# A change to a kernel

A Trainium2 kernel in Tile. Each change is traced through the code before it is run; then its result is given, and at the end why.

## The inputs

From the reference program:

~~~python
D_MODEL = 1024
BATCH = 1
SEQ = 1024
DEPTH = 2
HEAD_DIM = 64
ROT_DIM = HEAD_DIM // 4
ROPE_THETA = 500000.0
BLOCK = 128
NORM_EPS = 1e-6
RWKV_HEADS = 6
RWKV_WIDTH = RWKV_HEADS * HEAD_DIM
DECAY_RANK = 64
ICL_RANK = 64
GN_EPS = 64e-5
DECAY_SCALE = math.exp(-0.5)
DSA_HEADS = 4
DSA_WIDTH = DSA_HEADS * HEAD_DIM
IDX_HEADS = 8
IDX_DIM = 32
IDX_ROT_DIM = IDX_DIM // 4
DSA_TOPK = 256
DIL_WINDOWS = (128, 512, 2048)
DIL_RATES = (1, 4, 16)
DIL_GROUPS = 3
DIL_HEADS_PER_GROUP = 2
DIL_HEADS = DIL_GROUPS * DIL_HEADS_PER_GROUP
DIL_WIDTH = DIL_HEADS * HEAD_DIM
MIX_WIDTH = RWKV_WIDTH + DSA_WIDTH + DIL_WIDTH
PLE_DIM = 256
RWKV_COLS = (RWKV_WIDTH, RWKV_WIDTH, RWKV_WIDTH, RWKV_WIDTH, DECAY_RANK, ICL_RANK)
RWKV_IN_WIDTH = 4 * RWKV_WIDTH + DECAY_RANK + ICL_RANK
DSA_COLS = (DSA_WIDTH, HEAD_DIM, HEAD_DIM, IDX_HEADS * IDX_DIM, IDX_DIM, IDX_HEADS, DSA_WIDTH)
DSA_IN_WIDTH = 2 * DSA_WIDTH + 2 * HEAD_DIM + IDX_HEADS * IDX_DIM + IDX_DIM + IDX_HEADS
def setup_inputs(seed: int = 0) -> dict:
    key = jax.random.key(seed)
    ks = jax.random.split(key, 20)
    f32 = jnp.float32
    nrm = lambda kk, shape, scale: scale * jax.random.normal(kk, shape, f32)
    L = DEPTH
    return {
        'x': nrm(ks[0], (BATCH, SEQ, D_MODEL), 1.0),
        'p': nrm(ks[1], (DEPTH, BATCH, SEQ, PLE_DIM), 1.0),
        'norm_g': 1.0 + nrm(ks[2], (L, D_MODEL), 0.05),
        'w_in': nrm(ks[3], (L, D_MODEL, IN_COLS), D_MODEL ** -0.5),
        'tshift_mu': jax.random.uniform(ks[4], (L, RWKV_IN_WIDTH), f32),
        'rwkv_w0': jax.random.uniform(ks[5], (L, RWKV_WIDTH), f32, -6.0, 1.0),
        'rwkv_w_up': nrm(ks[6], (L, DECAY_RANK, RWKV_WIDTH), DECAY_RANK ** -0.5),
        'rwkv_a0': nrm(ks[7], (L, RWKV_WIDTH), 0.5),
        'rwkv_a_up': nrm(ks[8], (L, ICL_RANK, RWKV_WIDTH), ICL_RANK ** -0.5),
        'rwkv_k_k': 0.85 + nrm(ks[9], (L, RWKV_WIDTH), 0.05),
        'rwkv_k_a': 1.0 + nrm(ks[10], (L, RWKV_WIDTH), 0.05),
        'rwkv_r_k': nrm(ks[11], (L, RWKV_HEADS, HEAD_DIM), 0.1),
        'rwkv_ln_g': 1.0 + nrm(ks[12], (L, RWKV_WIDTH), 0.05),
        'rwkv_ln_b': nrm(ks[13], (L, RWKV_WIDTH), 0.01),
        'w_out': nrm(ks[14], (L, MIX_WIDTH, D_MODEL), 0.5 * MIX_WIDTH ** -0.5),
        'ple_norm_g': 1.0 + nrm(ks[15], (L, D_MODEL), 0.05),
        'ple_w_gate': nrm(ks[16], (L, D_MODEL, D_MODEL), D_MODEL ** -0.5),
        'ple_w_proj': nrm(ks[17], (L, PLE_DIM, D_MODEL), 0.5 * PLE_DIM ** -0.5),
        'final_norm_g': 1.0 + nrm(ks[18], (D_MODEL,), 0.05),
    }
def setup_inputs(seed=0):
    import zlib
    import numpy as np
    out = dict(_drawn_inputs(seed))
    spreads = {}
    factors = {'rwkv_w_up': 5.729,
     'rwkv_k_k': 18.848,
     'rwkv_k_a': 5.14,
     'rwkv_ln_g': 5.996,
     'rwkv_ln_b': 28.68,
     'ple_norm_g': 7.76}
    for name, (base, spread) in spreads.items():
        noise = np.random.default_rng([zlib.crc32(name.encode()), seed]).standard_normal(out[name].shape)
        drawn = base * np.exp(spread * noise) if base else spread * noise
        out[name] = __import__('jax').numpy.asarray(drawn.astype(out[name].dtype))
    for name, factor in factors.items():
        out[name] = (out[name] * factor).astype(out[name].dtype)
    return out
~~~

## The kernel

This version passes the check below. Parts that the changes do not touch are left out, as marked.

~~~python
import math
from contextlib import ExitStack, contextmanager
import numpy as np
import concourse.bass as bass
import concourse.tile as tile
from concourse import mybir
from concourse._compat import with_exitstack
F32 = mybir.dt.float32
F32R = mybir.dt.float32r
BF = mybir.dt.bfloat16
I32 = mybir.dt.int32
AF = mybir.ActivationFunctionType
OP = mybir.AluOpType
AX = mybir.AxisListType
PSUM = bass.MemoryType.PSUM
DRAM = bass.MemoryType.DRAM
SEQ = 1024
D = 1024
DEPTH = 2
NT = SEQ // 128
RATES = (1, 4, 8)
THETA = 500000.0
GN_EPS = 64e-5
# ... lines 24 to 29 stand in the diff
    j = np.arange(SEQ)
    return (j % n) * rate + j // n
def _const_layout():
    parts = []
    def add(name, arr):
        a = np.zeros((128, arr.shape[1]), np.float32)
        a[:arr.shape[0]] = arr
        parts.append((name, a))
    p = np.arange(128)
    add("ident", np.eye(128))
    def rope(order, half):
        inv = (THETA ** (-np.arange(half) / half)).astype(np.float32)
        ang = order.astype(np.float32)[:, None] * inv[None]
        c, s = np.cos(ang.astype(np.float64)), np.sin(ang.astype(np.float64))
        lay = lambda t: t.reshape(NT, 128, 2 * half).transpose(1, 0, 2).reshape(128, -1)
        return lay(np.concatenate([c, c], 1)), lay(np.concatenate([-s, s], 1))
    for g, r in enumerate(RATES):
# ... lines 47 to 49 left out
    c, s = rope(np.arange(SEQ), 4)
    add("ic", c)
    add("is", s)
    k = np.arange(128)
    own = k[None] <= p[:, None]
    add("m_prev", np.where(k[None] >= p[:, None], 0, NEG))
    add("m_own", np.where(own, 0, NEG))
    add("m_two", np.where(own & (k[None] % 2 == p[:, None] % 2), 0, NEG))
    add("m_idx", np.where(own, 0, FLOOR))
    s, t = (p % 64)[:, None], np.arange(64)[None]
    add("gmask", np.concatenate([s < t, s <= t], 1))
    add("bones", (p[:, None] // 64 == np.arange(2)[None]))
# ... lines 62 to 68 stand in the diff
        off += a.shape[1]
    return lay, np.concatenate([a for _, a in parts], 1).astype(np.float32)
LAYOUT, CONSTS = _const_layout()
@with_exitstack
def tile_kernel(ctx, tc, x, p, norm_g, w_in, tshift_mu, rwkv_w0, rwkv_w_up, rwkv_a0, rwkv_a_up, rwkv_k_k,
                rwkv_k_a, rwkv_r_k, rwkv_ln_g, rwkv_ln_b, w_out, ple_norm_g, ple_w_gate, ple_w_proj,
                final_norm_g, consts, out, dbg=None, depth=DEPTH, stop=None):
    nc = tc.nc
# ... lines 77 to 84 stand in the diff
    SP.dma_start(cst, consts)
    def C(name):
        o, n = LAYOUT[name]
        return cst[:, o:o + n]
    ident = C("ident")
    mhalf = cp.tile([128, 1], F32, name="mhalf")
    POOL.memset(mhalf, -0.5)
    def bank(tag, bufs, shape=None, name=None):
        return ps.tile(shape or [128, 512], F32, tag=tag, bufs=bufs, name=name or tag)
# ... lines 94 to 111 stand in the diff
        ACT.copy(H, src)
        DVE.tensor_tensor(L, src, H.bitcast(F32), OP.subtract)
    def rstd_of(dst, ss, scale, eps):
        POOL.tensor_scalar(dst, ss, scale, eps, OP.mult, OP.add)
        POOL.tensor_tensor(dst, dst, mhalf.to_broadcast(list(dst.shape)), OP.pow)
    PRM = {}
    _n = 0
    for nm, cnt in (("mu", 13), ("w0", 3), ("a0", 3), ("kk", 3), ("ka", 3), ("rk", 3), ("lg", 3), ("lb", 3)):
        PRM[nm] = (_n, cnt)
        _n += cnt
    def params(i):
        rows = cp.tile([_n, 128], F32, name="prows")
        srcs = dict(mu=tshift_mu[i], w0=rwkv_w0[i], a0=rwkv_a0[i], kk=rwkv_k_k[i], ka=rwkv_k_a[i],
                    rk=rwkv_r_k[i].rearrange("h d -> (h d)"), lg=rwkv_ln_g[i], lb=rwkv_ln_b[i])
        for nm, (o, cnt) in PRM.items():
            SP.dma_start(rows[o:o + cnt], srcs[nm].rearrange("(a b) -> a b", b=128))
        t = pst()
        PE.transpose(t[:, :_n], rows, ident[:_n, :_n])
        prm = cp.tile([128, 64], F32, name="prm")
        DVE.tensor_copy(prm[:, :_n], t[:, :_n])
        col = {nm: prm[:, o:o + cnt] for nm, (o, cnt) in PRM.items()}
# ... lines 133 to 137 left out
        DVE.tensor_scalar(col["c1"], col["ka"], -0.5, 1.0, OP.mult, OP.add)
        for nm in ("w0", "a0", "kk", "ka"):
            DVE.tensor_scalar(col[nm], col[nm], 0.5, None, OP.mult)
        return col
    yT = dp.tile([D, SEQ], F32, name="yT")
# ... lines 143 to 145 left out
    zr = dp.tile([1664, SEQ], F32, name="zr")
# ... lines 147 to 149 left out
        junk = np_.tile([128, D], BF, name="th", bufs=1)
        ss = np_.tile([128, 2], F32, name="ss", bufs=4)
        ACT.activation(junk, xt, AF.Square, accum_out=ss[:, 0:1])
# ... lines 153 to 160 left out
    def wload(wp, W, cols, rows=D):
# ... lines 162 to 183 left out
    def rope(wk, z, cs, sn, half):
        h = z.shape[2]
        cs = cs.rearrange("p (t o r) -> p t o r", t=NT, o=1)
        sn = sn.rearrange("p (t o r) -> p t o r", t=NT, o=1)
        bc = [128, NT, h, half]
        tmp = wk.tile([128, NT * 4 * 16], F32, name="th")[:, :NT * h * 2 * half]
        tmp = tmp.rearrange("p (t h r) -> p t h r", t=NT, h=h)
# ... lines 191 to 229 left out
        z = dz.tile([128, NT, 256], F32, name="zt", bufs=2)
# ... lines 231 to 239 left out
        z = dz.tile([128, NT, 256], F32, name="zt", bufs=2)
# ... lines 241 to 258 left out
        for nm in ("qS", "kS", "ikS", "iq", "v", "iw"):
# ... lines 260 to 302 left out
                junk = da.tile([128, SEQ], BF, name="bias")
# ... lines 304 to 319 left out
    def dsa_mask(ds, da, d):
# ... lines 321 to 329 left out
        for qb in range(2, NT):
# ... lines 331 to 338 left out
            bias = da.tile([128, SEQ], BF, name="bias")
# ... lines 340 to 348 left out
    def silu2(pool, g):
        n = g.shape[2]
        for t in range(0, NT, 512 // n):
            gg = g[:, t:t + 512 // n]
            th = pool.tile([128, 512 // n, n], F32, name="th")
            ACT.activation(th, gg, AF.Tanh, scale=0.5)
            DVE.scalar_tensor_tensor(gg, th, 1.0, gg, OP.add, OP.mult)
    def dsa_attend(i, da, d):
        qS, kS, v = d["qS"], d["kS"], d["v"]
        for qb in range(NT):
            n = (qb + 1) * 128
            qc = slice(qb * 128, n)
            bias = da.tile([128, SEQ], BF, name="bias", bufs=2)[:, :n]
            SP.dma_start(bias, biasd[qb])
            sg = da.tile([128, 256], F32, name="sg", bufs=2)
            SP.dma_start(sg, sgd[qc])
            st = da.tile([128, 4, 4], F32, name="st", bufs=2)
            o = pso()
            for h in range(4):
                b = psa().rearrange("p a b -> p (a b)")
                for c0 in range(0, n, 512):
                    kc = slice(c0, min(n, c0 + 512))
                    PE.matmul(b[:, kc], qS[:, h, qc], kS[:, 0, kc], start=True, stop=False)
                    PE.matmul(b[:, kc], qS[:64, h, qc], kS[:64, 1, kc], start=False, stop=True)
                pr = da.tile([128, SEQ], F32, name="pr", bufs=2)
                DVE.tensor_tensor_reduce(pr[:, :n], b[:, :n], bias, 1.0, FLOOR, OP.add, OP.max,
                                         accum_out=st[:, 0, h:h + 1])
                POOL.tensor_scalar(st[:, 1, h:h + 1], st[:, 0, h:h + 1], -0.125, None, OP.mult)
                ACT.activation(pr[:, :n], pr[:, :n], AF.Exp, bias=st[:, 1, h:h + 1], scale=0.125,
                               accum_out=st[:, 2, h:h + 1])
                for k0 in range(0, qb + 1, 4):
                    m = min(4, qb + 1 - k0)
                    t = psta()
                    for k in range(m):
                        PE.transpose(t[:, k * 128:(k + 1) * 128], pr[:, (k0 + k) * 128:(k0 + k + 1) * 128], ident)
                    pT = da.tile([128, 512], F32, name="pT", bufs=2)
                    ACT.copy(pT[:, :m * 128], t[:, :m * 128])
                    for k in range(m):
                        PE.matmul(o[:, h * 64:(h + 1) * 64], pT[:, k * 128:(k + 1) * 128], v[:, k0 + k],
# ... lines 388 to 394 stand in the diff
            DVE.tensor_tensor(y, y, sg, OP.mult)
# ... lines 396 to 402 stand in the diff
    def residues(T, rate):
        names = "abcd"[:len(T.shape) - 1]
        lhs = " ".join(names)
        return T.rearrange(f"{lhs} (i r) -> {lhs} r i", r=rate)
    def group_order(rate):
# ... lines 408 to 419 left out
    def dil_group(i, gi, wp, dl, HT, LT, g):
# ... lines 421 to 439 left out
        g["O", gi] = O = dl.tile([128, NT, 128], F32, name=f"O{gi}")
        for tt in range(NT):
# ... lines 442 to 444 left out
            lo = 0 if prev else 128
            kc = slice(tt * 128 - 128 + lo, tt * 128 + 128)
            om, _ = LAYOUT["m_prev"]
            mask = cst[:, om + lo:om + 256] if gi < 2 else C("m_two")
            b = psa()
            pr = dl.tile([128, 2, 256], F32, name="d2", bufs=3)
            nm = dl.tile([128, 2], F32, name="nm", bufs=2)
# ... lines 452 to 475 left out
    def dil_join(dl, g):
# ... lines 477 to 484 left out
        tmp = dl.tile([128, NT, 2], F32, name="jt")
# ... lines 486 to 489 left out
        ACT.activation(e, e, AF.Exp, scale=0.125)
# ... lines 491 to 497 left out
        for gi in range(3):
# ... lines 499 to 505 left out
            O = g["O", gi].rearrange("p t (h e) -> p t h e", h=2)
# ... lines 507 to 510 left out
            for j in range(2):
# ... lines 512 to 516 left out
                else:
                    ACT.copy(yv[:, j * 512 // n:(j + 1) * 512 // n], t.rearrange("p (r i) -> p r i", i=n))
            SP.dma_start(yT[(5 + gi) * 128:(6 + gi) * 128], y)
    def rwkv_z(i, wp, rz, HT, LT, col):
        for f2 in range(0, 13, 2):
            m = min(2, 13 - f2)
            w = wload(wp, w_in[i], [(RW + f2 * 128, m * 128)])
            for e in range(m):
                f = f2 + e
                fc = slice(e * 128, e * 128 + 128)
                z = rz.tile([128, SEQ], F32, name="q4", bufs=3)
                last = rz.tile([128, 1], F32, name="last", bufs=2)
                mu, mu1 = col["mu"][:, f:f + 1], col["mu1"][:, f:f + 1]
                for j in range(2):
                    c = slice(j * 512, j * 512 + 512)
                    b = psz()
                    mm3(b, [((w[k][0][:, fc], w[k][1][:, fc]), (HT[:, k, c], LT[:, k, c])) for k in range(8)])
                    ACT.activation(z[:, c], b, AF.Copy, scale=mu1)
                    DVE.scalar_tensor_tensor(z[:, j * 512 + 1:j * 512 + 512], b[:, :511], mu,
                                             z[:, j * 512 + 1:j * 512 + 512], OP.mult, OP.add)
                    if j == 0:
                        DVE.tensor_scalar(last, b[:, 511:512], mu, None, OP.mult)
                    else:
# ... lines 540 to 718 stand in the diff
        hrow = lambda h: slice(h % 2 * 64, h % 2 * 64 + 64)
        hcol = lambda h: slice(h * 64, h * 64 + 64)
        for c in range(4):
            e, cp_ = c % 2, c // 2
            s0, s1 = S
            br = slice(64 - 64 * e, 128 - 64 * e)
            sp = rk.tile([128, 3, 64], F32, name="sp", bufs=2)
            for h in range(2):
                POOL.tensor_tensor(sp[hrow(h)], s0[hrow(h), :, hrow(h)],
                                   PC[hrow(h), :, c:c + 1].to_broadcast([64, 3, 64]), OP.mult)
            b = psz()
            for pr in range(3):
                for h in (2 * pr, 2 * pr + 1):
                    PE.matmul(b[br, hcol(h)], G[:, e, cp_, h, :64], SV[:, cp_, e, hcol(h)], start=True, stop=False)
                    PE.matmul(b[br, hcol(h)], AR[:, pr, c, :64], s0[:, pr, hrow(h)], start=False, stop=True)
            rs = rk.tile([128, 384], F32, name="rs", bufs=2)
            ACT.copy(rs[br], b[br, :384])
            b = psz()
# ... lines 737 to 750 stand in the diff
                PE.matmul(o, s0[:, h // 2, hrow(h)], AR[:, h // 2, c, 64:], start=False, stop=True)
            ACT.copy(Y[:, :, c * 64:c * 64 + 64], b[:, :192].rearrange("p (r t) -> p r t", r=3))
# ... lines 753 to 773 stand in the diff
            yt = tw.tile([128, 8, 128], F32, name="hn", bufs=2)
            SP.dma_start(yt, yT[:, tk].rearrange("(k p) t -> p k t", p=128))
            split(HT[:, :, tk], LT[:, :, tk], yt)
        xb = tw.tile([128, NT, D], F32, name="xb")
        for tt in range(NT):
            SP.dma_start(xb[:, tt], src[tt * 128:tt * 128 + 128])
        gb = tw.tile([128, D], F32, name="gb")
        SP.dma_start(gb, ple_norm_g[i:i + 1].to_broadcast([128, D]))
        pH = tw.tile([128, 2, SEQ], F32R, name="pH")
        pL = tw.tile([128, 2, SEQ], F32R, name="pL")
        for n in range(4):
            cc = slice(n * 256, n * 256 + 256)
            w = wload(wp, w_out[i], [(n * 256, 256)])
            for tp in range(0, NT, 2):
                b = psz()
# ... lines 789 to 793 left out
                if n == 2:
                    for tt in (tp, tp + 1):
# ... lines 796 to 800 left out
                        tk = slice(tt * 128, tt * 128 + 128)
                        split(pH[:, :, tk], pL[:, :, tk], t[:, :256].rearrange("p (k t) -> p k t", k=2))
                if n == 3:
                    for tt in (tp, tp + 1):
                        norm_tile(tw, xb[:, tt], gb, HT, LT, slice(tt * 128, tt * 128 + 128))
        for n in range(4):
            cc = slice(n * 256, n * 256 + 256)
            wq = wload(wp, ple_w_proj[i], [(n * 256, 256)], rows=256)
            w = wload(wp, ple_w_gate[i], [(n * 256, 256)])
            for tp in range(0, NT, 2):
# ... lines 811 to 814 left out
                b = psz()
# ... lines 816 to 818 left out
                th = tw.tile([128, 512], F32, name="tg", bufs=2)
                ACT.activation(th, b, AF.Tanh, scale=0.5)
                DVE.scalar_tensor_tensor(th, th, 1.0, bp, OP.add, OP.mult)
                xx = xb[:, tp:tp + 2, cc]
                DVE.scalar_tensor_tensor(xx, th.rearrange("p (e c) -> p e c", e=2), 0.5, xx, OP.mult, OP.add)
# ... lines 824 to 829 stand in the diff
            e = min(gens, key=lambda e: (e[2] + 0.5) / e[1])
            e[2] += 1
            try:
                next(e[0])
                yield
            except StopIteration:
                gens.remove(e)
    def seq(*gens):
        for g in gens:
            yield from g
    def trace(g):
        for _ in g:
# ... lines 842 to 856 stand in the diff
                if i == 0:
                    tiles = ((tt, None) for tt in range(NT))
                else:
                    tiles = tail(i - 1, HT, LT, tw, wp, x if i == 1 else xres)
                for tt, xt in tiles:
                    tk = slice(tt * 128, tt * 128 + 128)
                    if xt is None:
                        xt = tw.tile([128, D], F32, name="xt", bufs=4)
                        SP.dma_start(xt, x[tk])
                    elif i < depth:
                        SP.dma_start(xres[tk], xt)
                    if i < depth:
                        norm_tile(tw, xt, gb, HT, LT, tk)
                        continue
                    junk = tw.tile([128, D], BF, name="th", bufs=1)
                    ss = tw.tile([128, 2], F32, name="ss", bufs=4)
                    ACT.activation(junk, xt, AF.Square, accum_out=ss[:, 0:1])
                    rstd_of(ss[:, 1:2], ss[:, 0:1], 1.0 / D, 1e-6)
                    DVE.scalar_tensor_tensor(xt, xt, ss[:, 1:2], gb, OP.mult, OP.mult)
                    SP.dma_start(out[tk], xt)
            if i == depth:
                return
            with psum_phase(2):
                col = params(i)
# ... lines 881 to 891 stand in the diff
                SP.dma_start(sgd.rearrange("(t p) c -> p t c", p=128), sg)
                trace(merge((zs, 13 + 3 * 10), (seq(dsa_select(sp_, zp, d), dsa_mask(ds, zp, d)), 31 + 6)))
                dil_join(zp, g)
# ... lines 895 to 902 stand in the diff
            S = [rk.tile([128, 3, 128], F32, name=f"S{j}") for j in range(2)]
# ... lines 904 to 913 stand in the diff
            return
_INS = ["x", "p", "norm_g", "w_in", "tshift_mu", "rwkv_w0", "rwkv_w_up", "rwkv_a0", "rwkv_a_up", "rwkv_k_k",
        "rwkv_k_a", "rwkv_r_k", "rwkv_ln_g", "rwkv_ln_b", "w_out", "ple_norm_g", "ple_w_gate", "ple_w_proj",
        "final_norm_g"]
def kernel(**inputs):
    import concourse.bacc as bacc
    from concourse.bass_utils import run_bass_kernel_spmd
    nc = bacc.Bacc("TRN2", target_bir_lowering=False, num_devices=1)
    arrays, args = {}, []
    for name in _INS + ["consts"]:
        a = np.ascontiguousarray(CONSTS if name == "consts" else inputs[name])
# ... lines 925 to 931 stand in the diff
~~~

## The check

Each version is built for the chip and then run in the instruction-level simulator with its race detector on. The run must end, and the outputs must be finite and agree with the reference within bounds. A version can fail by a data race, a semaphore race, a deadlock, NaN or inf, wrong values, a read of memory that it has not written, or a refusal by the build. The simulator fills memory that was never written with NaN and refuses most reads of bytes that still belong to an earlier tile. Tile gives a tile its slot at its first write; tiles of one tag take their slots in the order in which the code first writes them, while other ready work may be reordered; a deadlock over slots is found when the kernel is built.

## Change 1, to the kernel above

~~~diff
--- before.py
+++ after.py
@@ -24,6 +24,7 @@
 DECAY = math.exp(-0.5)
 NEG = -1e30
 FLOOR = -3e38
+SPLIT = 6
 RW, DS, DL = 0, 1664, 2600
 def _token_order(rate):
     n = SEQ // rate
@@ -62,7 +63,7 @@
     same = p[:, None] // 64 == k[None] // 64
     add("bsum", same)
     add("cmat", np.eye(128) - same / 64.0)
-    add("reset", np.repeat((np.arange(512) % 64 > 0)[None], 128, 0))
+    add("reset", np.repeat((np.arange(768) % 64 > 0)[None], 128, 0))
     off, lay = 0, {}
     for name, a in parts:
         lay[name] = (off, a.shape[1])
@@ -77,8 +78,8 @@
     PE, ACT, DVE, POOL, SP = nc.tensor, nc.scalar, nc.vector, nc.gpsimd, nc.sync
     dbg = dbg or (lambda name, ap: None)
     x, out = x[0], out[0]
-    cp = ctx.enter_context(tc.tile_pool(name="cp", bufs=1))
-    ps = ctx.enter_context(tc.tile_pool(name="ps", bufs=1, space=PSUM))
+    cp = ctx.enter_context(tc.tile_pool(name="cp", bufs=1, reuse_waits="tile"))
+    ps = ctx.enter_context(tc.tile_pool(name="ps", bufs=1, space=PSUM, reuse_waits="tile"))
     ph = [None, 0]
     dp = ctx.enter_context(tc.tile_pool(name="dp", bufs=1, space=DRAM))
     cst = cp.tile([128, CONSTS.shape[1]], F32, name="cst")
@@ -94,18 +95,16 @@
     def psz():
         return bank("z", 2)
     def pst():
-        return ph[0].tile([128, 512], F32, name="t", bufs=ph[1])
+        return ph[0].tile([128, 512], F32, name="t", bufs=2)
     def psta():
         return ph[0].tile([128, 512], F32, name="ta", bufs=1)
     @contextmanager
     def psum_phase(wide):
-        with tc.tile_pool(name="ph", bufs=1, space=PSUM) as pool:
+        with tc.tile_pool(name="ph", bufs=1, space=PSUM, reuse_waits="tile") as pool:
             ph[:] = pool, wide
             yield
     def psa():
         return ph[0].tile([128, 2, 512], F32, name="a", bufs=ph[1])
-    def psr():
-        return ph[0].tile([128, 512], F32, name="r", bufs=1)
     def pso():
         return ph[0].tile([128, 512], F32, name="o", bufs=1)
     def split(H, L, src):
@@ -388,7 +387,7 @@
                                   start=k0 + k == 0, stop=k0 + k == qb)
                 yield
             DVE.reciprocal(st[:, 3], st[:, 2])
-            y = da.tile([128, 256], F32, name="y", bufs=2)
+            y = da.tile([128, 256], F32, name="y")
             DVE.scalar_tensor_tensor(y.rearrange("p (h e) -> p h e", h=4), o[:, :256].rearrange("p (h e) -> p h e", h=4),
                                      0.5, st[:, 3].rearrange("p (h o) -> p h o", o=1).to_broadcast([128, 4, 64]),
                                      OP.mult, OP.mult)
@@ -396,7 +395,7 @@
             t = psta()
             for j in range(2):
                 PE.transpose(t[:, j * 128:(j + 1) * 128], y[:, j * 128:(j + 1) * 128], ident)
-            yt = da.tile([128, 256], F32, name="yt", bufs=2)
+            yt = da.tile([128, 256], F32, name="yt")
             ACT.copy(yt, t[:, :256])
             SP.dma_start(yT[3 * 128:5 * 128, qc].rearrange("(j p) t -> p j t", p=128),
                          yt.rearrange("p (j t) -> p j t", j=2))
@@ -540,179 +539,189 @@
                         POOL.tensor_tensor(z[:, 512:513], z[:, 512:513], last, OP.add)
                 SP.dma_start(zr[f * 128:f * 128 + 128], z)
                 yield
-    def rwkv_prep(i, hf, rk, R, col, lora):
-        tc0 = hf * 256
+    def rwkv_prep(hf, rk, R, col, lora):
+        tk = slice(hf * 256, hf * 256 + 256)
+        PC = R["PC"] = rk.tile([128, 3, 4], F32, name="PC", bufs=3)
+        AR = R["AR"] = rk.tile([128, 3, 4, 128], F32, name="AR", bufs=2)
+        BK = R["BK"] = rk.tile([128, 3, 2, 256], F32, name="BK")
+        t2 = R["t2"] = rk.tile([128, 3, 256], F32, name="t2", bufs=3)
+        wide = lambda: rk.tile([128, 3, 256], F32, name="w2", bufs=6)
+        one = lambda nm, pr: col[nm][:, pr:pr + 1]
+        ch = lambda t: t.rearrange("p r (c s) -> p r c s", s=64)
+        wa = rk.tile([128, 256], F32, name="wa")
+        SP.dma_start(wa, zr[1536:1664, tk])
+        k, r, v = (rk.tile([128, 3, 256], F32, name="z" + nm) for nm in "krv")
+        R["v"] = v
+        for j, t in ((1, k), (0, r), (2, v)):
+            SP.dma_start(t, zr[j * 384:j * 384 + 384, tk].rearrange("(r p) t -> p r t", p=128))
+        ACT.activation(wa[:64], wa[:64], AF.Tanh)
+        def product(lhsT, rhs, use):
+            t = pst(), pst()
+            for pr in range(3):
+                o = t[pr // 2][:, pr % 2 * 256:pr % 2 * 256 + 256]
+                PE.matmul(o, lhsT(pr), rhs(pr), start=True, stop=True)
+            for pr in range(3):
+                use(pr, t[pr // 2][:, pr % 2 * 256:pr % 2 * 256 + 256])
+        fc = lambda pr: slice(pr * 128, pr * 128 + 128)
+        x1, ta, cum, P, iP = wide(), wide(), wide(), wide(), wide()
+        product(lambda pr: lora[:64, fc(pr)], lambda pr: wa[:64],
+                lambda pr, b: ACT.activation(x1[:, pr], b, AF.Tanh, scale=0.5, bias=one("w0", pr)))
+        DVE.tensor_scalar(x1, x1, 1.0, None, OP.add)
+        fl = lambda t: t.rearrange("p r t -> p (r t)")
+        DVE.tensor_tensor_scan(fl(cum), C("reset"), fl(x1), 0.0, OP.mult, OP.add)
+        yield
+        product(lambda pr: lora[64:, fc(pr)], lambda pr: wa[64:],
+                lambda pr, b: ACT.activation(ta[:, pr], b, AF.Tanh, scale=0.5, bias=one("a0", pr)))
+        sq = wide()
+        for pr in range(3):
+            ACT.activation(sq[:, pr], k[:, pr], AF.Square, scale=one("kk", pr))
+        inv = headsum_rstd(rk, sq, 4.0, 1e-24, OP.max)
+        ACT.activation(P, cum, AF.Exp, scale=-0.5 * DECAY)
+        ACT.activation(iP, cum, AF.Exp, scale=0.5 * DECAY)
+        POOL.tensor_copy(PC, ch(P)[:, :, :, 63])
+        yield
+        ke, kh = wide(), wide()
+        for pr in range(3):
+            DVE.tensor_scalar(ke[:, pr], ta[:, pr], one("ka", pr), one("c1", pr), OP.mult, OP.add)
+        DVE.tensor_tensor(ke, ke, k, OP.mult)
+        for pr in range(3):
+            DVE.scalar_tensor_tensor(kh[:, pr], k[:, pr], one("kk", pr), inv(pr), OP.mult, OP.mult)
+        yield
+        DVE.scalar_tensor_tensor(AR[:, :, :, 1:64], ch(kh)[:, :, :, 1:], -2.0, ch(P)[:, :, :, :63], OP.mult, OP.mult)
+        POOL.tensor_scalar(AR[:, :, :, 0], ch(kh)[:, :, :, 0], -2.0, None, OP.mult)
+        DVE.tensor_tensor(AR[:, :, :, 64:], ch(r), ch(P), OP.mult)
+        DVE.scalar_tensor_tensor(kh, ta, 1.0, kh, OP.add, OP.mult)
+        pair = lambda t: t.rearrange("p r (c s) -> p r c s", s=128)
+        DVE.tensor_tensor(BK[:, :, :, 64:192], pair(kh), pair(iP), OP.mult)
+        for e in range(2):
+            half = lambda t: pair(t)[:, :, :, e * 64:e * 64 + 64]
+            POOL.tensor_tensor(BK[:, :, :, e * 192:e * 192 + 64], half(ke), half(iP), OP.mult)
+        yield
+        for pr in range(3):
+            DVE.scalar_tensor_tensor(ke[:, pr], ke[:, pr], one("rk", pr), r[:, pr], OP.mult, OP.mult)
+        product(lambda pr: C("bsum"), lambda pr: ke[:, pr],
+                lambda pr, b: DVE.tensor_tensor(t2[:, pr], b, v[:, pr], OP.mult))
+        yield
+    def rwkv_cross(rk, R):
+        v, BK, AR = R["v"], R["BK"], R["AR"]
         G = R["G"] = rk.tile([128, 2, 2, 6, 128], F32, name="G", bufs=2)
-        AR = R["AR"] = rk.tile([128, 3, 4, 128], F32, name="AR", bufs=2)
         BKt = R["BKt"] = rk.tile([128, 4, 3, 128], F32, name="BKt", bufs=2)
         SV = R["SV"] = rk.tile([128, 2, 2, 384], F32, name="SV", bufs=2)
         POOL.memset(SV[:64, :, 1], 0.0)
         POOL.memset(SV[64:, :, 0], 0.0)
-        PC = R["PC"] = rk.tile([128, 3, 4], F32, name="PC", bufs=2)
-        wa = rk.tile([128, 256], F32, name="w2", bufs=8)
-        SP.dma_start(wa, zr[1536:1664, tc0:tc0 + 256])
-        ACT.activation(wa[:64], wa[:64], AF.Tanh)
         gm = C("gmask").rearrange("p (a b c) -> p a b c", a=1, b=1).to_broadcast([128, 2, 2, 128])
-        ch = lambda t: t.rearrange("p (c s) -> p c s", s=64)
         for pr in range(3):
-            fc = slice(pr * 128, pr * 128 + 128)
-            one = lambda nm: col[nm][:, pr:pr + 1]
-            zt = {}
-            for j, nm in enumerate("rkvg"):
-                zt[nm] = rk.tile([128, 256], F32, name="z" + nm, bufs=1)
-                SP.dma_start(zt[nm], zr[j * 384 + pr * 128:j * 384 + pr * 128 + 128, tc0:tc0 + 256])
-            r, k, v, g = (zt[nm] for nm in "rkvg")
-            b = psz()[:, :256]
-            PE.matmul(b, lora[:64, fc], wa[:64], start=True, stop=True)
-            cum = rk.tile([128, 256], F32, name="w2", bufs=8)
-            x1 = rk.tile([128, 256], F32, name="w2", bufs=8)
-            ACT.activation(x1, b, AF.Tanh, scale=0.5, bias=one("w0"))
-            DVE.tensor_scalar(x1, x1, 1.0, None, OP.add)
-            DVE.tensor_tensor_scan(cum, C("reset")[:, :256], x1, 0.0, OP.mult, OP.add)
-            P = rk.tile([128, 256], F32, name="w2", bufs=8)
-            iP = rk.tile([128, 256], F32, name="w2", bufs=8)
-            ACT.activation(P, cum, AF.Exp, scale=-0.5 * DECAY)
-            ACT.activation(iP, cum, AF.Exp, scale=0.5 * DECAY)
-            POOL.tensor_copy(PC[:, pr], ch(P)[:, :, 63])
-            yield
-            b = psz()[:, :256]
-            PE.matmul(b, lora[64:, fc], wa[64:], start=True, stop=True)
-            ta = rk.tile([128, 256], F32, name="w2", bufs=8)
-            ACT.activation(ta, b, AF.Tanh, scale=0.5, bias=one("a0"))
-            ke = rk.tile([128, 256], F32, name="w2", bufs=8)
-            DVE.tensor_scalar(ke, ta, one("ka"), one("c1"), OP.mult, OP.add)
-            DVE.tensor_tensor(ke, ke, k, OP.mult)
-            sq = rk.tile([128, 256], F32, name="w2", bufs=8)
-            ACT.activation(sq, k, AF.Square, scale=one("kk"))
-            inv = headsum_rstd(rk, sq, 4.0, 1e-24, OP.max)
-            kh = rk.tile([128, 256], F32, name="w2", bufs=8)
-            DVE.scalar_tensor_tensor(kh, k, one("kk"), inv, OP.mult, OP.mult)
-            yield
-            a_ = AR[:, pr, :, :64]
-            DVE.scalar_tensor_tensor(a_[:, :, 1:], ch(kh)[:, :, 1:], -2.0, ch(P)[:, :, :63], OP.mult, OP.mult)
-            POOL.tensor_scalar(a_[:, :, 0], ch(kh)[:, :, 0], -2.0, None, OP.mult)
-            DVE.tensor_tensor(AR[:, pr, :, 64:], ch(r), ch(P), OP.mult)
-            DVE.scalar_tensor_tensor(kh, ta, 1.0, kh, OP.add, OP.mult)
-            BK = rk.tile([128, 2, 256], F32, name="BK")
-            pair = lambda t: t.rearrange("p (c s) -> p c s", s=128)
-            DVE.tensor_tensor(BK[:, :, 64:192], pair(kh), pair(iP), OP.mult)
-            for e in range(2):
-                half = lambda t: pair(t)[:, :, e * 64:e * 64 + 64]
-                POOL.tensor_tensor(BK[:, :, e * 192:e * 192 + 64], half(ke), half(iP), OP.mult)
-            yield
-            DVE.scalar_tensor_tensor(ke, ke, one("rk"), r, OP.mult, OP.mult)
-            b = psz()[:, :256]
-            PE.matmul(b, C("bsum"), ke, start=True, stop=True)
-            t2 = R["t2", pr] = rk.tile([128, 256], F32, name=f"t2{pr}", bufs=2)
-            DVE.tensor_tensor(t2, b, v, OP.mult)
-            th = rk.tile([128, 256], F32, name="w2", bufs=8)
-            ACT.activation(th, g, AF.Tanh, scale=0.5)
-            sg = R["sg", pr] = rk.tile([128, 256], F32, name=f"sg{pr}", bufs=2)
-            DVE.scalar_tensor_tensor(sg, th, 1.0, g, OP.add, OP.mult)
-            yield
-            t = pst()[:, :256]
-            for c in range(2):
-                PE.transpose(t[:, c * 128:c * 128 + 128], v[:, c * 128:c * 128 + 128], ident)
-            t = t.rearrange("p (c f) -> p c f", c=2)
             for e in range(2):
                 h = slice(e * 64, e * 64 + 64)
-                ACT.copy(SV[h, :, e, fc], t[h])
-            t = pst()
-            for c in range(4):
-                PE.transpose(t[:, c * 128:c * 128 + 128], BK[:, c // 2, c % 2 * 128:c % 2 * 128 + 128], ident)
-            ACT.copy(BKt[:, :, pr], t.rearrange("p (c f) -> p c f", c=4))
-            yield
-            for e in range(2):
-                h = slice(e * 64, e * 64 + 64)
-                b = psz()
+                b = pst()
                 for c in range(4):
-                    PE.matmul(b[:, c * 128:c * 128 + 128], BK[h, c // 2, c % 2 * 128:c % 2 * 128 + 128],
+                    PE.matmul(b[:, c * 128:c * 128 + 128], BK[h, pr, c // 2, c % 2 * 128:c % 2 * 128 + 128],
                               AR[h, pr, c], start=True, stop=True)
                 DVE.tensor_tensor(G[:, :, :, 2 * pr + e].rearrange("p a c f -> p c a f"),
                                   b.rearrange("p (c a f) -> p c a f", c=2, a=2), gm, OP.mult)
             yield
+        for pr in range(3):
+            t = pst()
+            for c in range(4):
+                PE.transpose(t[:, c * 128:c * 128 + 128], BK[:, pr, c // 2, c % 2 * 128:c % 2 * 128 + 128], ident)
+            ACT.copy(BKt[:, :, pr], t.rearrange("p (c f) -> p c f", c=4))
+        for c in range(2):
+            t = pst()
+            for pr in range(3):
+                PE.transpose(t[:, pr * 128:pr * 128 + 128], v[:, pr, c * 128:c * 128 + 128], ident)
+            for e in range(2):
+                h = slice(e * 64, e * 64 + 64)
+                ACT.copy(SV[h, c, e], t[h, :384])
+        yield
     def headsum_rstd(rk, sq, scale, low, op):
-        s = psr()
+        s = pst()
         for c in range(2):
-            PE.matmul(s[:, 2 * c:2 * c + 2], sq[:, c * 128:c * 128 + 128], C("bones"), start=True, stop=True)
-        st = rk.tile([128, 4], F32, name="hst", bufs=2)
-        DVE.tensor_scalar(st, s[:, :4], scale, low, OP.mult, op)
-        POOL.tensor_tensor(st, st, mhalf.to_broadcast([128, 4]), OP.pow)
-        bc = rk.tile([128, 4, 64], F32, name="w2", bufs=8)
-        POOL.tensor_copy(bc, st.rearrange("p (c o) -> p c o", o=1).to_broadcast([128, 4, 64]))
-        t = pst()[:, :256]
-        for c in range(2):
-            PE.transpose(t[:, c * 128:c * 128 + 128], bc[:, 2 * c:2 * c + 2].rearrange("p h e -> p (h e)"), ident)
-        return t
-    def rwkv_inverse(hf, rk, R):
+            for pr in range(3):
+                o = (c * 3 + pr) * 2
+                PE.matmul(s[:, o:o + 2], sq[:, pr, c * 128:c * 128 + 128], C("bones"), start=True, stop=True)
+        st = rk.tile([128, 12], F32, name="hst", bufs=2)
+        DVE.tensor_scalar(st, s[:, :12], scale, low, OP.mult, op)
+        POOL.tensor_tensor(st, st, mhalf.to_broadcast([128, 12]), OP.pow)
+        bc = rk.tile([128, 12, 64], F32, name="bc")
+        POOL.tensor_copy(bc, st.rearrange("p (c o) -> p c o", o=1).to_broadcast([128, 12, 64]))
+        t = pst(), pst()
+        for pr in range(3):
+            for c in range(2):
+                o = pr % 2 * 256 + c * 128
+                i0 = (c * 3 + pr) * 2
+                PE.transpose(t[pr // 2][:, o:o + 128], bc[:, i0:i0 + 2].rearrange("p h e -> p (h e)"), ident)
+        return lambda pr: t[pr // 2][:, pr % 2 * 256:pr % 2 * 256 + 256]
+    def rwkv_inverse(hf, rk, R, AT):
         G = R["G"]
         base = lambda e: 64 - 64 * e
-        blk, blx, blt = (dp.tile([4, 12, 32, 32], F32, name=n, bufs=2) for n in ("blk", "blx", "blt"))
-        for e in range(2):
-            for u in range(2):
+        blk = dp.tile([2, 2, 12, 32, 32], F32, name="blk", bufs=2)
+        blx = dp.tile([2, 2, 12, 32, 16], F32, name="blx", bufs=2)
+        blt = dp.tile([2, 2, 2, 12, 16, 32], F32, name="blt", bufs=2)
+        for u in range(2):
+            for e in range(2):
                 rows = slice(base(e) + 32 * u, base(e) + 32 * u + 32)
-                SP.dma_start(blk[2 * e + u].rearrange("q s t -> s q t"),
+                SP.dma_start(blk[u, e].rearrange("q s t -> s q t"),
                              G[rows, e, :, :, 32 * u:32 * u + 32].rearrange("s c h t -> s (c h) t"))
-        AT = rk.tile([48, 32, 32], F32, name="w4", bufs=4)
-        X = rk.tile([48, 32, 32], F32, name="w4", bufs=4)
-        SP.dma_start(AT, blk.rearrange("g q s t -> (g q) s t"))
+        for par in range(2):
+            SP.dma_start(AT[64 * par:64 * par + 48], blk.rearrange("u e q s t -> (u e q) s t"))
+        X = rk.tile([112, 16, 32], F32, name="X")
         yield
         POOL.memset(X, 0.0)
-        POOL.memset(X.rearrange("p t s -> p (t s)")[:, ::33], 1.0)
-        tmps = [rk.tile([48, 32, 32], F32, name="w4", bufs=4) for _ in range(2)]
+        POOL.memset(X[:64].rearrange("p i t -> p (i t)")[:, ::34], 1.0)
+        POOL.memset(X[64:].rearrange("p i t -> p (i t)")[:, 1::34], 1.0)
+        tmps = [rk.tile([112, 16, 32], F32, name=f"xt{k}") for k in range(2)]
         for j in range(31):
-            for eng, tmp, c0, c1 in ((DVE, tmps[0], 0, min(j + 1, 8)), (POOL, tmps[1], 8, j + 1)):
+            for eng, tmp, c0, c1 in ((DVE, tmps[0], 0, min(j // 2 + 1, SPLIT)), (POOL, tmps[1], SPLIT, j // 2 + 1)):
                 n, m = 31 - j, c1 - c0
                 if m <= 0:
                     continue
-                tm = tmp.rearrange("p t s -> p (t s)")[:, :n * m].rearrange("p (t s) -> p t s", s=m)
-                eng.tensor_tensor(tm, AT[:, j, j + 1:].rearrange("p (t o) -> p t o", o=1).to_broadcast([48, n, m]),
-                                  X[:, j:j + 1, c0:c1].to_broadcast([48, n, m]), OP.mult)
-                eng.tensor_tensor(X[:, j + 1:, c0:c1], X[:, j + 1:, c0:c1], tm, OP.add)
+                tm = tmp.rearrange("p i t -> p (i t)")[:, :n * m].rearrange("p (i t) -> p i t", i=m)
+                eng.tensor_tensor(tm, AT[:, j:j + 1, j + 1:].to_broadcast([112, m, n]),
+                                  X[:, c0:c1, j:j + 1].to_broadcast([112, m, n]), OP.mult)
+                eng.tensor_tensor(X[:, c0:c1, j + 1:], X[:, c0:c1, j + 1:], tm, OP.add)
             if j % 8 == 7:
                 yield
-        tmp = tmps[0]
-        DVE.tensor_copy(tmp, X.rearrange("p t s -> p s t"))
-        SP.dma_start(blx.rearrange("g q s t -> (g q) s t"), X)
-        SP.dma_start(blt.rearrange("g q s t -> (g q) s t"), tmp)
+        Xn = tmps[0].rearrange("p i t -> p (i t)").rearrange("p (t i) -> p t i", i=16)
+        DVE.tensor_copy(Xn, X.rearrange("p i t -> p t i"))
         TT = R["TT"] = rk.tile([128, 2, 6, 64], F32, name="TT", bufs=2)
-        XA = rk.tile([128, 2, 6, 32], F32, name="XA")
-        T1 = rk.tile([128, 2, 6, 32], F32, name="T1")
-        rd = lambda t, g: t[g].rearrange("q s t -> s q t")
+        XA = rk.tile([128, 12, 2, 16], F32, name="XA")
         fl = lambda t: t.rearrange("s c h t -> s (c h) t")
+        for par in range(2):
+            SP.dma_start(blt[par].rearrange("u e q i t -> (u e q) i t"), X[64 * par:64 * par + 48])
+            SP.dma_start(blx[par].rearrange("e q t i -> (e q) t i"), Xn[64 * par:64 * par + 24])
         for e in range(2):
             lo = slice(base(e), base(e) + 32)
             hi = slice(base(e) + 32, base(e) + 64)
-            SP.dma_start(fl(XA[lo]), rd(blx, 2 * e))
-            SP.dma_start(fl(TT[lo, :, :, :32]), rd(blt, 2 * e))
-            SP.dma_start(fl(TT[hi, :, :, 32:]), rd(blt, 2 * e + 1))
+            for par in range(2):
+                SP.dma_start(XA[lo, :, par], blx[par, e].rearrange("q t i -> t q i"))
+                SP.dma_start(fl(TT[lo.start + par:lo.stop:2, :, :, :32]), blt[par, 0, e].rearrange("q i t -> i q t"))
+                SP.dma_start(fl(TT[hi.start + par:hi.stop:2, :, :, 32:]), blt[par, 1, e].rearrange("q i t -> i q t"))
             POOL.memset(TT[hi, :, :, :32], 0.0)
         yield
-        for cp2 in range(1):
-            cs = slice(2 * cp2, 2 * cp2 + 2)
-            b = pst()[:, :384].rearrange("p (c h s) -> p c h s", c=2, h=6)
-            for c in range(2):
-                for h in range(6):
-                    for e in range(2):
-                        lo = slice(base(e), base(e) + 32)
-                        hi = slice(base(e) + 32, base(e) + 64)
-                        cp_ = 2 * cp2 + c
-                        PE.matmul(b[hi, c, h], G[lo, e, cp_, h, 32:64], XA[lo, cp_, h], start=True, stop=True)
-            for e in range(2):
-                hi = slice(base(e) + 32, base(e) + 64)
-                ACT.copy(T1[hi, cs], b[hi])
-            b = pst()[:, :384].rearrange("p (c h s) -> p c h s", c=2, h=6)
-            for c in range(2):
-                for h in range(6):
-                    for e in range(2):
-                        lo = slice(base(e), base(e) + 32)
-                        hi = slice(base(e) + 32, base(e) + 64)
-                        cp_ = 2 * cp2 + c
-                        PE.matmul(b[lo, c, h], T1[hi, cp_, h], TT[hi, cp_, h, 32:], start=True, stop=True)
-            for e in range(2):
-                lo = slice(base(e), base(e) + 32)
-                ACT.copy(TT[lo, cs, :, 32:], b[lo])
-            yield
+        R["XA"] = XA
+    def rwkv_merge(rk, R):
+        G, TT, XA = R["G"], R["TT"], R["XA"]
+        base = lambda e: 64 - 64 * e
+        lo = lambda e: slice(base(e), base(e) + 32)
+        hi = lambda e: slice(base(e) + 32, base(e) + 64)
+        T1 = rk.tile([128, 2, 6, 32], F32, name="T1")
+        b = psz()[:, :384].rearrange("p (c h s) -> p c h s", c=2, h=6)
+        for c in range(2):
+            for h in range(6):
+                for e in range(2):
+                    PE.matmul(b[hi(e), c, h], G[lo(e), e, c, h, 32:64],
+                              XA[lo(e), c * 6 + h].rearrange("p a i -> p (a i)"), start=True, stop=True)
+        for e in range(2):
+            ACT.copy(T1[hi(e)].rearrange("p c h (i a) -> p (c h) i a", a=2),
+                     b[hi(e)].rearrange("p c h (a i) -> p (c h) i a", a=2))
+        b = psz()[:, :384].rearrange("p (c h s) -> p c h s", c=2, h=6)
+        for c in range(2):
+            for h in range(6):
+                for e in range(2):
+                    PE.matmul(b[lo(e), c, h], T1[hi(e), c, h], TT[hi(e), c, h, 32:], start=True, stop=True)
+        for e in range(2):
+            ACT.copy(TT[lo(e), :, :, 32:], b[lo(e)])
+        yield
     def rwkv_chain(hf, rk, R, S):
         G, AR, BKt, SV, PC, TT = (R[n] for n in ("G", "AR", "BKt", "SV", "PC", "TT"))
         Y = R["Y"] = rk.tile([128, 3, 256], F32, name="Y", bufs=2)
@@ -737,14 +746,14 @@
             for h in range(6):
                 PE.matmul(b[br, hcol(h)], TT[br, cp_, h], rs[br, hcol(h)], start=True, stop=True)
             ACT.copy(SV[br, cp_, e], b[br, :384])
-            b = psr()
+            b = psz()
             for h in range(6):
                 PE.matmul(b[hrow(h), h // 2 * 64:h // 2 * 64 + 64], BKt[:, c, h // 2, hrow(h)],
                           SV[:, cp_, e, hcol(h)], start=True, stop=True)
             for h in range(6):
                 DVE.scalar_tensor_tensor(s1[hrow(h), h // 2, hrow(h)], b[hrow(h), h // 2 * 64:h // 2 * 64 + 64],
                                          PC[hrow(h), h // 2, c:c + 1], sp[hrow(h), h // 2], OP.mult, OP.add)
-            b = psr()
+            b = psz()
             for h in range(6):
                 o = b[hrow(h), h // 2 * 64:h // 2 * 64 + 64]
                 PE.matmul(o, SV[:, cp_, e, hcol(h)], G[:, e, cp_, h, 64:], start=True, stop=False)
@@ -753,21 +762,28 @@
             S.reverse()
             yield
     def rwkv_out(hf, rk, R, col):
+        dv = rk.tile([128, 3, 256], F32, name="dv")
+        g = rk.tile([128, 3, 256], F32, name="zg")
+        sg = rk.tile([128, 3, 256], F32, name="sg")
+        SP.dma_start(g, zr[1152:1536, hf * 256:hf * 256 + 256].rearrange("(r p) t -> p r t", p=128))
+        ACT.activation(sg, g, AF.Tanh, scale=0.5)
+        DVE.scalar_tensor_tensor(sg, sg, 1.0, g, OP.add, OP.mult)
+        sq = R["Y"]
         for pr in range(3):
-            one = lambda nm: col[nm][:, pr:pr + 1]
-            b = psz()[:, :256]
+            b = pst()[:, :256]
             PE.matmul(b, C("cmat"), R["Y"][:, pr], start=True, stop=True)
-            dv = rk.tile([128, 256], F32, name="w2", bufs=8)
-            sq = rk.tile([128, 256], F32, name="w2", bufs=8)
-            ACT.copy(dv, b)
-            ACT.activation(sq, b, AF.Square)
-            inv = headsum_rstd(rk, sq, 1.0 / 64, GN_EPS, OP.add)
-            DVE.tensor_tensor(dv, dv, inv, OP.mult)
-            DVE.tensor_scalar(dv, dv, one("lg"), one("lb"), OP.mult, OP.add)
-            POOL.tensor_tensor(dv, dv, R["t2", pr], OP.add)
-            DVE.scalar_tensor_tensor(dv, dv, 0.5, R["sg", pr], OP.mult, OP.mult)
-            SP.dma_start(yT[pr * 128:pr * 128 + 128, hf * 256:hf * 256 + 256], dv)
-            yield
+            ACT.copy(dv[:, pr], b)
+        yield
+        POOL.tensor_tensor(sq, dv, dv, OP.mult)
+        inv = headsum_rstd(rk, sq, 1.0 / 64, GN_EPS, OP.add)
+        for pr in range(3):
+            DVE.tensor_tensor(dv[:, pr], dv[:, pr], inv(pr), OP.mult)
+            DVE.tensor_scalar(dv[:, pr], dv[:, pr], col["lg"][:, pr:pr + 1], col["lb"][:, pr:pr + 1], OP.mult, OP.add)
+        yield
+        POOL.tensor_tensor(dv, dv, R["t2"], OP.add)
+        DVE.scalar_tensor_tensor(dv, dv, 0.5, sg, OP.mult, OP.mult)
+        SP.dma_start(yT[:384, hf * 256:hf * 256 + 256].rearrange("(r p) t -> p r t", p=128), dv)
+        yield
     def tail(i, HT, LT, tw, wp, src):
         for h in range(NT):
             tk = slice(h * 128, h * 128 + 128)
@@ -824,6 +840,14 @@
                 if n == 3:
                     yield tp, xb[:, tp]
                     yield tp + 1, xb[:, tp + 1]
+    def urgent(g, ahead):
+        while True:
+            with tc.high_priority(ahead):
+                try:
+                    next(g)
+                except StopIteration:
+                    return
+            yield
     def merge(*gens):
         gens = [[g, n, 0] for g, n in gens]
         while gens:
@@ -842,15 +866,15 @@
             pass
     for i in range(depth + 1):
         ds_ = ExitStack()
-        ds = ds_.enter_context(tc.tile_pool(name="ds", bufs=1)) if i < depth else None
+        ds = ds_.enter_context(tc.tile_pool(name="ds", bufs=1, reuse_waits="tile")) if i < depth else None
         with ExitStack() as act:
-            hp = act.enter_context(tc.tile_pool(name="hp", bufs=1))
-            wp = act.enter_context(tc.tile_pool(name="wp", bufs=1))
+            hp = act.enter_context(tc.tile_pool(name="hp", bufs=1, reuse_waits="tile"))
+            wp = act.enter_context(tc.tile_pool(name="wp", bufs=1, reuse_waits="tile"))
             HT = hp.tile([128, 8, SEQ], F32R, name="HT")
             LT = hp.tile([128, 8, SEQ], F32R, name="LT")
             with ExitStack() as cur:
                 cur.enter_context(psum_phase(2))
-                tw = cur.enter_context(tc.tile_pool(name="tw", bufs=1))
+                tw = cur.enter_context(tc.tile_pool(name="tw", bufs=1, reuse_waits="tile"))
                 gb = tw.tile([128, D], F32, name="gbn")
                 SP.dma_start(gb, norm_g[i:i + 1].to_broadcast([128, D]) if i < depth else
                              final_norm_g.rearrange("(o d) -> o d", o=1).to_broadcast([128, D]))
@@ -881,11 +905,11 @@
             dbg("HT", HT.bitcast(F32))
             with ExitStack() as cur:
                 cur.enter_context(psum_phase(2))
-                sp_ = cur.enter_context(tc.tile_pool(name="sp", bufs=1))
-                with tc.tile_pool(name="dz", bufs=1) as dz:
+                sp_ = cur.enter_context(tc.tile_pool(name="sp", bufs=1, reuse_waits="tile"))
+                with tc.tile_pool(name="dz", bufs=1, reuse_waits="tile") as dz:
                     d = dsa_z(i, wp, ds, dz, HT, LT)
                     trace(dsa_index(sp_, dz, d))
-                zp = cur.enter_context(tc.tile_pool(name="zp", bufs=1))
+                zp = cur.enter_context(tc.tile_pool(name="zp", bufs=1, reuse_waits="tile"))
                 g = {}
                 zs = seq(rwkv_z(i, wp, zp, HT, LT, col), *[dil_group(i, gi, wp, zp, HT, LT, g) for gi in range(3)])
                 sg = gate_token(wp, zp, w_in[i], [(DS + 680, 256)], HT, LT, natural, "vg", 1)
@@ -895,8 +919,8 @@
                 dbg("zr", zr)
         with ExitStack() as cur:
             cur.enter_context(psum_phase(1))
-            rk = cur.enter_context(tc.tile_pool(name="rk", bufs=1))
-            da = cur.enter_context(tc.tile_pool(name="da", bufs=1))
+            rk = cur.enter_context(tc.tile_pool(name="rk", bufs=1, reuse_waits="tile"))
+            da = cur.enter_context(tc.tile_pool(name="da", bufs=1, reuse_waits="tile"))
             lora = rk.tile([128, 384], F32, name="lora")
             SP.dma_start(lora[:64], rwkv_w_up[i])
             SP.dma_start(lora[64:], rwkv_a_up[i])
@@ -904,10 +928,20 @@
             for s_ in S:
                 POOL.memset(s_, 0.0)
             Rs = [{} for _ in range(4)]
-            before = lambda q: seq(rwkv_prep(i, q, rk, Rs[q], col, lora), rwkv_inverse(q, rk, Rs[q]))
-            after = lambda q: seq(rwkv_chain(q, rk, Rs[q], S), rwkv_out(q, rk, Rs[q], col))
-            rw = seq(before(0), *[merge((after(q), 7), (before(q + 1), 24)) for q in range(3)], after(3))
-            trace(merge((rw, 24 * 4 + 7 * 4), (dsa_attend(i, da, d), 32)))
+            AT = rk.tile([112, 32, 32], F32, name="AT")
+            POOL.memset(AT[32:64], 0.0)
+            E = lambda q: urgent(rwkv_prep(q, rk, Rs[q], col, lora), 1000)
+            P = lambda q: urgent(rwkv_cross(rk, Rs[q]), 2000)
+            V = lambda q: urgent(rwkv_inverse(q, rk, Rs[q], AT), 3000)
+            M = lambda q: urgent(rwkv_merge(rk, Rs[q]), 4000)
+            K = lambda q: urgent(rwkv_chain(q, rk, Rs[q], S), 4000)
+            O = lambda q: urgent(rwkv_out(q, rk, Rs[q], col), 1000)
+            rw = seq(E(0), P(0), merge((V(0), 5), (seq(E(1), P(1)), 9)), M(0),
+                     merge((K(0), 4), (seq(V(1), E(2)), 10)), M(1),
+                     merge((K(1), 4), (seq(P(2), V(2), O(0), E(3)), 17)), M(2),
+                     merge((K(2), 4), (seq(P(3), V(3), O(1)), 12)), M(3),
+                     merge((K(3), 4), (O(2), 3)), O(3))
+            trace(merge((rw, 100), (dsa_attend(i, da, d), 32)))
             dbg("yT", yT)
         ds_.close()
         if stop == "mix":
@@ -925,7 +959,7 @@
         arrays[f"in_{name}_dram"] = a
         args.append(nc.dram_tensor(f"in_{name}_dram", a.shape, mybir.dt.from_np(a.dtype), kind="ExternalInput").ap())
     args.append(nc.dram_tensor("out_0_dram", (1, SEQ, D), F32, kind="ExternalOutput").ap())
-    with tile.TileContext(nc) as tc:
+    with tile.TileContext(nc, schedule_with_timeline_sim=True) as tc:
         tile_kernel(tc, *args)
     r = run_bass_kernel_spmd(nc, [arrays], core_ids=[0])
     return r.results[0]["out_0_dram"]
~~~

### Trace

1. Hunks in order.
- `SPLIT = 6`; the const `reset` grows from 512 to 768 columns.
- All SBUF and PSUM pools, and `ph`, take `reuse_waits="tile"`; `pst` has 2 buffers; tag `r` goes.
- `da` tiles `y` and `yt` drop to 1 buffer.
- `rwkv_prep` is split into prep (E) and cross (P), three pairs wide. `headsum_rstd` handles 12 columns. The inverse (V) works on 112 partitions with column parity. Merge (M) is separate, the chain (K) moves from `psr` to `psz`, and out (O) is widened.
- `urgent`, a new order of generators, an `AT` tile made once, `schedule_with_timeline_sim=True`.

2. PSUM banks. Phase 1: `z` 2 + `t` 2 + `ta` 1 + `a` 1×2 + `o` 1 = 8. Phase 2: `z` 2 + `t` 2 + `a` 2×2 = 8 with the tags printed there. Both fill the eight banks of the Trainium skill's PSUM page exactly. All `psr` callers in the printed code are replaced.

3. Could `pst` starve? `product` takes two tiles: pr 0 and 1 in the first (columns 0:256, 256:512), pr 2 in the second. `headsum_rstd` takes `s`, frees it at the `st` read, then takes two that live across the yield until `kh`. Between them E asks for no `pst`. The generators merged beside E are K (`psz`), V (none) and attend (`psta`, `psa`, `pso`). P and O use `pst`, but always in the same `seq` as E, or beside K only. No third live tile arises.

4. `w2`, 6 buffers, 8 tiles per E. First writes run x1, cum, ta, sq, P, iP, ke, kh. `ke` needs one slot: x1 ends at the scan. `kh` needs another: cum ends at the two Exp calls and sq at the bones matmuls. `ta` stays live until `kh, ta, 1.0, kh`, so call order (ta second) would have been fatal, but slots follow first writes. Live at the peak: ta, P, iP, ke, kh.

5. Lifetimes over quarters. The order is E0 P0 | V0 with E1 P1 | M0 | K0 with V1 E2 | M1 | K1 with P2 V2 O0 E3 | M2 | K2 with P3 V3 O1 | M3 | K3 with O2 | O3.
- `BK` and `zv`, 1 buffer: E1 after P0, E2 after P1, E3 after P2.
- `AR`, 2: E2 writes AR(2) while K0 still reads AR(0). K0 needs only `psz`, `sp`, `rs` and `Y`, nothing of E2, so it finishes. E3 beside K1 is the same.
- `PC`, 3: PC(3) takes PC(0), done in K0.
- `t2`, 3: t2(3) needs O0, which stands before E3.
- `G`, `BKt`, `SV`, 2: P2 follows K0, P3 follows K1. `TT`, 2: V2 and V3 likewise.
- `XA`, 1: V1 after M0, V2 after M1, V3 after M2.
- `Y`, 2: K2 needs O0, K3 needs O1; both come earlier.
No cycle appears. `R["XA"]` is set after V's last yield, but M starts only once the merge has exhausted V.

6. Prep arithmetic. The scan runs over 768 flat elements; `reset` is zero at each multiple of 64, so each pair and chunk restarts. Rows are r at 0, k at 384, v at 768, g at 1152, as before. `AR` at [:, :, :, 1:64] matches kh[1:] and P[:63], with column 0 written by POOL. `BK` columns 64:192 take kh; 0:64 and 192:256 take ke, covering all 256. The dims r and c merge by stride (512 = 4·128, 256 = 4·64). POOL touches no PSUM in any of this.

7. Headsum. Column (c·3+pr)·2 is written by the matmul and read as `i0`; the transpose lands at `t[pr//2]`, offset pr%2·256 + c·128, which `inv(pr)` returns. In O, `sq = R["Y"]` is overwritten after the cmat matmuls read Y; the tracked WAR orders this.

8. Inverse, initial state. Partition u·24+e·12+q, copied at 0 and at 64. X[i,t] holds column s = 2i+par. The diagonal is at 34i (0…510, 16 elements) for par 0 and 34i+1 (1…511) for par 1. Partitions 48:64 of X are memset by `POOL.memset(X, 0.0)`; of AT through `AT[32:64]`, whose rows 32:48 the DMA then overwrites. Nothing unwritten is read.

9. Inverse, loop. j=0: DVE m=1, n=31; par 1 multiplies X[0,0]=0, harmless. j=12: DVE m=6, POOL columns 6:7, n=18. j=30: DVE 6, POOL 10, n=1. The needed columns, 2i+par ≤ j, are within j//2+1. Temporaries peak far under 512. DVE and POOL write disjoint columns and own separate temporaries.

10. Round trip through DRAM. `blt[par]` is (u e q) i t against X[64par:+48]: 48×16×32. `blx[par]` takes Xn rows 64par:+24, the u=0 half, as (e q) t i. `XA[lo, :, par]` receives t q i = 32×12×16. `TT[lo.start + par:lo.stop:2]` has 16 partitions s=2i+par and receives i q t. Is a partition step of 2 legal? The Trainium skill's rule that a compute operand steps one row in dim 0 binds engines; for DMAs it faults partition steps in later dims. This step is in dim 0, so nothing quoted there forbids it.

11. Merge. XA's columns arrive as (a i), the product keeps that order, and the ACT copy writes `(i a)` from `(a i)`, restoring s=2i+a; both sides are 32×12×16×2. The second matmul uses T1[hi] and TT[hi, …, 32:], loaded from u=1. The TT quadrants are then complete: lo left by DMA, lo right by ACT, hi left by memset, hi right by DMA. In the first product the e=0 matmuls use row tile 64 and write quadrant 96; e=1 uses row 0 and quadrant 32. They share a bank across row tiles. The skill measured the collision for one bank × quadrant, and here the quadrants differ, though it also quotes AWS's wider caution.

12. Cross. G index 2·pr+e and the a/c split match K's `G[:, e, cp_, h]`. `SV[h, c, e]` takes 384 columns, the other halves being zeroed; K fills those later.

13. Chain on `psz`: each tile is drained before two more are asked for; M and K are sequential in code, and attend uses no `z`. No starvation.

14. Space. `rk` sums to about 153,000 bytes: G 24,576; w2 18,432; AR, BKt, SV 12,288 each; t2 and zk/zr/zv 9,216 each; the rest smaller. `da` is about 20,700. cp and `ds` rest on lines left out, so the total cannot be formed. It may be near 208 KiB; the cut of `y` and `yt` fits a tight budget.

15. Attend with one `y` and one `yt`: block qb+1 writes after the transposes and the DMA of block qb, which depend on nothing later.

16. Weighing. No wrong index, unwritten read or slot cycle was found. What remains is SBUF space and the unseen meaning of `reuse_waits` and the scheduler flag. The riskiest new access is the parity-strided load of TT, closed by `blt[par, 0, e].rearrange("q i t -> i q t")` matching s=2i+par. The forecast is a pass, with refusal for space as the main alternative.

Verdict before the run: it passes the check (chance of passing: 77 in 100).

### Result

The version passed the check.

## Why change 1 passed

A near version deadlocked:

~~~text
DeadlockException: Deadlock detected!
Tile zg_6741 (needed by I-6746, InstDMACopy from kernel.py::557) is waiting for a slot of tag 'zg' (without tag= or offset=, a tile's tag is its name) of pool 'rk' (bufs=1); all of that tag's slots are held by zg_6051.
Tile sg_6046 (needed by I-6273, InstActivation from kernel.py::605) is waiting for a slot of tag 'sg' (without tag= or offset=, a tile's tag is its name) of pool 'rk' (bufs=2); all of that tag's slots are held by sg_5106, sg_5314.
[cut]
~~~

From that version to this one (the hunks that bear on the fault; one other is left out):

~~~diff
--- before.py
+++ after.py
@@ -545,6 +545,5 @@
         AR = R["AR"] = rk.tile([128, 3, 4, 128], F32, name="AR", bufs=2)
         BK = R["BK"] = rk.tile([128, 3, 2, 256], F32, name="BK")
-        t2 = R["t2"] = rk.tile([128, 3, 256], F32, name="t2", bufs=2)
-        sg = R["sg"] = rk.tile([128, 3, 256], F32, name="sg", bufs=2)
+        t2 = R["t2"] = rk.tile([128, 3, 256], F32, name="t2", bufs=3)
         wide = lambda: rk.tile([128, 3, 256], F32, name="w2", bufs=6)
         one = lambda nm, pr: col[nm][:, pr:pr + 1]
@@ -552,7 +551,7 @@
         wa = rk.tile([128, 256], F32, name="wa")
         SP.dma_start(wa, zr[1536:1664, tk])
-        k, r, g, v = (rk.tile([128, 3, 256], F32, name="z" + nm) for nm in "krgv")
+        k, r, v = (rk.tile([128, 3, 256], F32, name="z" + nm) for nm in "krv")
         R["v"] = v
-        for j, t in ((1, k), (0, r), (2, v), (3, g)):
+        for j, t in ((1, k), (0, r), (2, v)):
             SP.dma_start(t, zr[j * 384:j * 384 + 384, tk].rearrange("(r p) t -> p r t", p=128))
         ACT.activation(wa[:64], wa[:64], AF.Tanh)
@@ -603,6 +602,4 @@
         product(lambda pr: C("bsum"), lambda pr: ke[:, pr],
                 lambda pr, b: DVE.tensor_tensor(t2[:, pr], b, v[:, pr], OP.mult))
-        ACT.activation(sg, g, AF.Tanh, scale=0.5)
-        DVE.scalar_tensor_tensor(sg, sg, 1.0, g, OP.add, OP.mult)
         yield
     def rwkv_cross(rk, R):
@@ -767,4 +764,9 @@
     def rwkv_out(hf, rk, R, col):
         dv = rk.tile([128, 3, 256], F32, name="dv")
+        g = rk.tile([128, 3, 256], F32, name="zg")
+        sg = rk.tile([128, 3, 256], F32, name="sg")
+        SP.dma_start(g, zr[1152:1536, hf * 256:hf * 256 + 256].rearrange("(r p) t -> p r t", p=128))
+        ACT.activation(sg, g, AF.Tanh, scale=0.5)
+        DVE.scalar_tensor_tensor(sg, sg, 1.0, g, OP.add, OP.mult)
         sq = R["Y"]
         for pr in range(3):
@@ -780,5 +782,5 @@
         yield
         POOL.tensor_tensor(dv, dv, R["t2"], OP.add)
-        DVE.scalar_tensor_tensor(dv, dv, 0.5, R["sg"], OP.mult, OP.mult)
+        DVE.scalar_tensor_tensor(dv, dv, 0.5, sg, OP.mult, OP.mult)
         SP.dma_start(yT[:384, hf * 256:hf * 256 + 256].rearrange("(r p) t -> p r t", p=128), dv)
         yield
@@ -937,5 +939,5 @@
             rw = seq(E(0), P(0), merge((V(0), 5), (seq(E(1), P(1)), 9)), M(0),
                      merge((K(0), 4), (seq(V(1), E(2)), 10)), M(1),
-                     merge((K(1), 4), (seq(P(2), V(2), E(3), O(0)), 17)), M(2),
+                     merge((K(1), 4), (seq(P(2), V(2), O(0), E(3)), 17)), M(2),
                      merge((K(2), 4), (seq(P(3), V(3), O(1)), 12)), M(3),
                      merge((K(3), 4), (O(2), 3)), O(3))
~~~

With four quarters in flight, the danger is a tile that only O frees. The near version gave `t2` and `sg` `bufs=2`, filled both in E, and ran O(0) after E(3).

Its message fits. `sg_5106` and `sg_5314` are likely E(0)'s and E(1)'s. `sg_6046`, E(2)'s, waits for `sg` slots that only O frees, at the final product. `zg_6741`, E(3)'s, waits for `zg_6051`, which E(2) cannot release before writing `sg`. E(2)'s `t2` waits for O(0) too. What holds O(0) itself is cut from the message. Likely it is tag `t`: E(2)'s bsum product keeps its `pst` tiles until `t2` has a slot, and O(0)'s own `pst` tiles come later in code order.

The passing version has `t2` with `bufs=3`, so E(2) needs no O. `seq(P(2), V(2), O(0), E(3))` frees t2(0) before E(3) asks for a fourth. `zg` and `sg` are made inside `rwkv_out`, and each O ends before the next. The deciding rule, that first writes of a tag follow code order, is the checker's stated rule, and the message shows the waits. Which of the edits suffices alone is not run.

The trace in hindsight. Step 5 decided it: "t2(3) needs O0, which stands before E3". It never treated `zg` and `sg`, which the near run shows as the blocked tags. They are safe because both live only inside one O.

Step 9 is false: "POOL columns 6:7, n=18"; n = 31 − 12 = 19.
Step 4 is false: "call order (ta second) would have been fatal"; at `kh` only ta, P, iP, ke and kh are live, 5 of 6 slots.

Steps 14 and 16 left space, `reuse_waits` and the scheduler flag open on unprinted matter; the pass settles these for the build. Step 11's two row tiles in one bank stay open for the chip.

To carry over. When generators for successive quarters are reordered or overlapped, count for each tag how many quarters have written it before the generator that last reads the oldest one appears in code order, and compare that count with `bufs`.
